# A change to a kernel

A Trainium2 kernel in Tile for eight cores. Each change is traced through the code before it is run; then its result is given, and at the end why.

## The inputs

From the reference program:

~~~python
D_MODEL = 2048
BATCH = 1
SEQ = 512
DEPTH = 2
CHUNK = 64
N_META = 16
D_A = D_MODEL // 2
CONV_WIDTH = 31
H_B = 8
DH_B = D_MODEL // (2 * H_B)
D_C = D_MODEL // 8
H_IDX = 16
D_IDX = 64
TOPK_MAX = 256
Q_BLOCK = 128
N_BUCKETS = 32
MAX_DISTANCE = 128
D_MIX_EVEN = D_A + H_B * DH_B
EVEN_SPLITS = (D_A, D_A, D_A, H_B * DH_B, D_C, H_B * DH_B, H_IDX * D_IDX, D_IDX, H_IDX)
P_EVEN = sum(EVEN_SPLITS)
H_C = 16
DK_C = D_MODEL // H_C
DV_C = D_MODEL // H_C
D_REC = H_C * DK_C
N_EVEN = (DEPTH + 1) // 2
N_ODD = DEPTH // 2
RMS_EPS = 1e-6
LN_EPS = 1e-5
NEG_INF = -1e30
kernel_name = 'chunk_causal_hybrid_conv_dsa_hgrn2'
_drawn_inputs = setup_float32
def setup_float32(seed: int = 0) -> dict:
    key = jax.random.key(0)
    ks = jax.random.split(key, 20)
    nrm = lambda k, shape, s: jax.random.normal(k, shape, jnp.float32) * s
    return {
        'x': nrm(ks[0], (BATCH, SEQ, D_MODEL), 1.0),
        'meta_tokens': nrm(ks[1], (N_META, D_MODEL), 1.0),
        'norm_gain': 1.0 + nrm(ks[2], (DEPTH, D_MODEL), 0.02),
        'final_norm_gain': 1.0 + nrm(ks[3], (D_MODEL,), 0.02),
        'rel_bias_table': nrm(ks[4], (N_BUCKETS, H_B), 0.5),
        'w_in_even': nrm(ks[5], (N_EVEN, D_MODEL, P_EVEN), D_MODEL ** -0.5),
        'conv_w': nrm(ks[6], (N_EVEN, CONV_WIDTH, D_A), CONV_WIDTH ** -0.5),
        'conv_b': nrm(ks[7], (N_EVEN, D_A), 0.01),
        'conv_ln_gain': 1.0 + nrm(ks[8], (N_EVEN, D_A), 0.02),
        'conv_ln_bias': nrm(ks[9], (N_EVEN, D_A), 0.01),
        'kv_norm_gain': 1.0 + nrm(ks[10], (N_EVEN, D_C), 0.02),
        'w_uk': nrm(ks[11], (N_EVEN, H_B, D_C, DH_B), D_C ** -0.5),
        'w_uv': nrm(ks[12], (N_EVEN, H_B, D_C, DH_B), D_C ** -0.5),
        'w_out_even': nrm(ks[13], (N_EVEN, D_MIX_EVEN, D_MODEL), D_MIX_EVEN ** -0.5),
        'w_in_odd': nrm(ks[14], (N_ODD, D_MODEL, 4 * D_REC), D_MODEL ** -0.5),
        'lb_logits': nrm(ks[15], (DEPTH, D_REC), 0.1),
        'rec_norm_gain': 1.0 + nrm(ks[16], (N_ODD, D_REC), 0.02),
        'w_out_odd': nrm(ks[17], (N_ODD, D_REC, D_MODEL), D_REC ** -0.5),
    }
def setup_float32(seed=0):
    import zlib
    import numpy as np
    out = dict(_drawn_inputs(seed))
    spreads = {}
    factors = {'norm_gain': 2.893,
     'final_norm_gain': 8.64,
     'conv_b': 8.0,
     'conv_ln_gain': 31.73,
     'conv_ln_bias': 58.231,
     'kv_norm_gain': 8.0,
     'lb_logits': 8.0,
     'rec_norm_gain': 25.773}
    for name, (base, spread) in spreads.items():
        noise = np.random.default_rng([zlib.crc32(name.encode()), seed]).standard_normal(out[name].shape)
        drawn = base * np.exp(spread * noise) if base else spread * noise
        out[name] = __import__('jax').numpy.asarray(drawn.astype(out[name].dtype))
    for name, factor in factors.items():
        out[name] = (out[name] * factor).astype(out[name].dtype)
    return out
def setup_inputs():
    return {k: jnp.asarray(v).astype(jnp.bfloat16) for k, v in setup_float32(0).items()}
~~~

## The kernel

This version passes the check below. Parts that the changes do not touch are left out, as marked.

~~~python
import math
import ml_dtypes
import numpy as np
import concourse.bass as bass
from concourse import mybir
BF = mybir.dt.bfloat16
F32 = mybir.dt.float32
ALU = mybir.AluOpType
ACT = mybir.ActivationFunctionType
AX = mybir.AxisListType
T = 528
D = 2048
NJ = 66
ALLAX = ("core_a", "core_b", "hbm")
NEG = -1.0e30
MARK = -3.0e38
VLEN = 656
HALF = ((0, 272), (272, 256))
def input_shard_spec():
    return {
        "conv_w": (None, None, ALLAX),
        "conv_b": (None, ALLAX),
        "conv_ln_gain": (None, ALLAX),
        "conv_ln_bias": (None, ALLAX),
# ... lines 25 to 31 left out
def _bucket(rel):
    nb, max_exact = 16, 8
    ret = np.where(rel > 0, nb, 0)
    n = np.abs(rel)
    nf = np.maximum(n, 1).astype(np.float32)
    large = max_exact + (
        np.log(nf / np.float32(max_exact)) / np.float32(math.log(128 / max_exact)) * np.float32(nb - max_exact)
    ).astype(np.int32)
    large = np.minimum(large, nb - 1)
    return ret + np.where(n < max_exact, n, large)
def _chunk(t):
    return np.where(t < 16, 0, 1 + (t - 16) // 64)
class _Consts:
    def __init__(self):
        self.cols = []
        self.at = {}
        self.n = 0
    def add(self, name, a):
        full = np.zeros((128, a.shape[1]), np.float32)
        full[: a.shape[0]] = a
        self.at[name] = (self.n, a.shape[0], a.shape[1])
        self.cols.append(full)
        self.n += a.shape[1]
    def array(self):
        return np.concatenate(self.cols, 1)
# ... lines 57 to 96 left out
def kernel(tc, ins, outs):
    nc = tc.nc
    G = [list(range(8))]
    pid = nc.partition_id()
    V, S, P, PE = nc.vector, nc.scalar, nc.gpsimd, nc.tensor
    dma = nc.sync.dma_start
# ... lines 103 to 106 left out
    vtab = nc.dram_tensor("vtab_own", [8, VLEN], BF)
    def dbg(name, ap, shape, dt):
        if not DBG:
            return
        d = nc.dram_tensor("dbg_" + name, shape, dt)
        dma(out=d[:], in_=ap)
# ... lines 113 to 116 left out
    wiv = ins["w_in_odd"][0].rearrange("(k p) n -> p k n", p=128)
    def gather(cc_pool_dst, src, pat):
        with tc.collective(replica_groups=G, shared_outs=[cc_pool_dst], sems=1) as cc:
            inc = cc.remote_dma_broadcast_einops(cc_pool_dst, src, remote_sem=cc.sems[0], repeat=pat)
            cc.wait_inc(cc.sems[0], inc, acquire=[cc_pool_dst])
    def a2a(dst, src):
        with tc.collective(replica_groups=G, shared_outs=[dst], sems=1) as cc:
            inc = cc.remote_dma_broadcast_einops(dst, src, remote_sem=cc.sems[0], rearrange="R p S f -> S p R f")
            cc.wait_inc(cc.sems[0], inc, acquire=[dst])
    per = tc.sbuf_pool(name="per", bufs=1)
    per_p = per.__enter__()
    ar_cm = tc.sbuf_pool(name="arena", bufs=1)
    ar = ar_cm.__enter__()
    def A(name, shape, dt, off):
        return ar.tile(shape, dt, name=name, offset=off)
# ... lines 132 to 135 left out
    def wide():
        return psw.tile([128, 2, 512], F32, name="wide", tag="wide")
    def one():
        return pso.tile([128, 512], F32, name="one", tag="one")
    def oneb():
        return pso.tile([128, 1024], BF, name="oneb", tag="one")
    cbt = per_p.tile([128, cb.n], BF, name="cbt")
    cft = per_p.tile([128, cf.n], F32, name="cft")
    def B(name, rows=None, lo=0, hi=None):
        o, r, n = cb.at[name]
        return cbt[: (rows or r), o + lo : o + (n if hi is None else hi)]
    def F(name, rows=None, lo=0, hi=None):
        o, r, n = cf.at[name]
        return cft[: (rows or r), o + lo : o + (n if hi is None else hi)]
    mh = per_p.tile([128, 8], F32, name="mh")
    pv = per_p.tile([128, 64], F32, name="pv")
    wout1 = per_p.tile([128, 16, 256], BF, name="wout1")
    win2 = [None] * 4
    h = per_p.tile([128, 2, T], F32, name="h")
    rh1 = per_p.tile([128, T], F32, name="rh1")
    rs1 = per_p.tile([128, 8], F32, name="rs1")
    hg = [per_p.tile([128, 2, n], BF, name=f"hg{i}") for i, (_, n) in enumerate(HALF)]
    def rstd_cols(ss, n, scale, eps, pool, nm, eng=None):
        v = pool.tile([128, 8], F32, name=nm + "_v")
        r = pool.tile([128, 8], F32, name=nm + "_r")
        (eng or V).tensor_scalar(v[:, :n], ss, scale, eps, ALU.mult, ALU.add)
        P.tensor_tensor(r[:, :n], v[:, :n], mh[:, :n], ALU.pow)
        return r
    def bcast_hl(cols, m, pool, nm):
        hl = pool.tile([128, m, 2], BF, name=f"{nm}_hl")
        V.tensor_copy(hl[:, :, 0], cols)
        V.tensor_tensor(hl[:, :, 1], cols, hl[:, :, 0], ALU.subtract)
        return hl
    def bcast_row(hl, m, pool, nm):
        pt = oneb()
        PE.transpose(pt[: 2 * m, :128], hl[:].rearrange("p a b -> p (a b)"), B("id"))
        rw = pool.tile([2 * m, 128], BF, name=f"{nm}_rw")
        S.copy(rw[:], pt[: 2 * m, :128])
        return rw
    def bcast_mm(dsts, rw, m):
        for j, o in enumerate(dsts):
            PE.matmul(o, B("pair", 2 * m, lo=j, hi=j + 1).to_broadcast([2 * m, 128]), rw[:, : o.shape[-1]], start=True, stop=True)
    def bcast(dsts, cols, m, pool, nm):
        bcast_mm(dsts, bcast_row(bcast_hl(cols, m, pool, nm), m, pool, nm), m)
    man = tc.manual_schedule()
    man.__enter__()
    with tc.sbuf_pool(name="l0", bufs=1) as l0:
        warm = l0.tile([1, 8], F32, name="warm")
        sso = l0.tile([128, 8], F32, name="sso")
        ub = l0.tile([128, 30 + T], BF, name="ub")
# ... lines 186 to 191 left out
        prow0 = l0.tile([16, 128], BF, name="prow0")
        prow = l0.tile([36, 128], BF, name="prow")
        prow2 = l0.tile([10, 128], BF, name="prow2")
        NP = {"g0": 0}
# ... lines 196 to 199 left out
        def prm(name, ap, rows, eng=nc.gpsimd):
            NP[name] = 16 + cur[0]
            if cur[0] < 36:
                eng.dma_start(out=prow[cur[0] : cur[0] + rows], in_=ap)
            else:
                eng.dma_start(out=prow2[cur[0] - 36 : cur[0] - 36 + rows], in_=ap)
            cur[0] += rows
# ... lines 207 to 211 left out
        def pc(name, i=0):
            return pv[:, NP[name] + i : NP[name] + i + 1]
# ... lines 214 to 217 left out
        for n in range(4):
            dma(out=xt[n][:], in_=x[128 * n : 128 * n + 128])
            if n == 0:
                nc.sync.dma_start(
                    out=xo[0:2], in_=meta.rearrange("(j r) d -> r j d", r=8)[bass.ds(pid, 1)].rearrange("a j d -> (a j) d")
                )
                nc.sync.dma_start(
                    out=xo[2:66], in_=x.rearrange("(j r) d -> r j d", r=8)[bass.ds(pid, 1)].rearrange("a j d -> (a j) d")
                )
            if n == 1:
                for q in range(2):
                    ks_ = slice(8 * q, 8 * q + 8)
                    dma(out=wqi[:, ks_], in_=w1v[:, ks_, bass.ds(pid * 128 + 5376, 128)])
        dma(out=mt[:], in_=meta[:, :])
        dma(out=wkw[:], in_=w1v[:, :, 6400:6480])
        wm = A("wm", [128, 5, 16, 128], BF, 112256)
        def load_wm(si):
            base = (0, 1024, 3072, 4352, 2048)[si]
            dma(out=wm[:, si], in_=w1v[:, :, bass.ds(pid * 128 + base, 128)])
        dma(out=cft[:], in_=cf_dram[:])
        load_wm(0)
# ... lines 239 to 241 left out
        prm("gf", ins["final_norm_gain"].rearrange("(k p) -> k p", p=128), 2, nc.sync)
        prm("g1", g0[1].rearrange("(r k p) -> r k p", r=8, p=128)[bass.ds(pid, 1)].rearrange("a k p -> (a k) p"), 2, nc.sync)
        wc = A("wc", [128, 16, 256], BF, 104064)
        def spin(n):
            po_ = one()
            for _ in range(n):
                PE.matmul(po_[:, :256], B("id"), cbt[:, 0:256], start=True, stop=True)
# ... lines 249 to 254 left out
        cwh = l0.tile([128, 31], F32, name="cwh")
        lnq = l0.tile([128, 2], F32, name="lnq")
# ... lines 257 to 259 left out
        xoT = l0.tile([128, 16, 66], BF, name="xoT")
# ... lines 261 to 267 left out
        def xtrans_half(n, half):
            pt = oneb()
            for k in range(8):
                kk = 8 * half + k
                PE.transpose(pt[:, 128 * k : 128 * k + 128], xt[n][:, 128 * kk : 128 * kk + 128], B("id"))
            dst = xT[:, 8 * half : 8 * half + 8, 16 + 128 * n : 144 + 128 * n]
            (S.copy if half == 0 else V.tensor_copy)(dst, pt[:].rearrange("p (a b) -> p a b", b=128))
        def xtrans(n):
            if n < 4:
                xtrans_half(n, 0)
                xtrans_half(n, 1)
            else:
                pt = oneb()
                for k in range(16):
                    PE.transpose(pt[:, 16 * k : 16 * k + 16], mt[:, 128 * k : 128 * k + 128], B("id", 16, hi=16))
                V.tensor_copy(xT[:, :, 0:16], pt[:, :256].rearrange("p (a b) -> p a b", b=16))
        gb_ = pv[:, 0:16].unsqueeze(2)
        rrall = l0.tile([128, 8], F32, name="rrall")
        dg = A("cdiag", [128, 31, 128], BF, 96128)
        def taps(lo, hi):
            for i in range(lo, hi):
                P.tensor_scalar(dg[:, i], B("id"), cwh[:, i : i + 1], 1.0, ALU.mult, ALU.mult)
        qbd = A("qbd", [128, 8, 2, 128], BF, 4096)
        gbc = gb_.to_broadcast([128, 16, 128])
        xog = l0.tile([128, 16, 66], BF, name="xog")
# ... lines 293 to 314 left out
        def qi_mm(half, hls=(0, 1)):
            if 0 in hls:
                pqs[half] = one()
            pq = pqs[half]
            t0 = 16 + 256 * half
            for hl in hls:
                for k in range(16):
                    PE.matmul(
                        pq[:, :256], wqi_hl[:, hl, k], xT[:, k, t0 : t0 + 256], start=(hl == 0 and k == 0), stop=(hl == 1 and k == 15)
                    )
        qsend = A("qsend", [128, 8, 2, 64], BF, 0)
        def qi_out(half):
            js = slice(32 * half, 32 * half + 32)
            pqv = pqs[half][:, :256].rearrange("p (j r) -> p r j", r=8)
            S.copy(qsend[:, :, 0, js], pqv)
            V.tensor_tensor(qsend[:, :, 1, js], pqv, qsend[:, :, 0, js], ALU.subtract)
        xn = A("xn", [128, 16, T], BF, 79232)
        def norm(k0, k1):
            for k in range(k0, k1):
                if k % 4 == 3:
                    S.activation(xn[:, k], xT[:, k], ACT.Copy, scale=pc("g0", k))
                else:
                    V.tensor_scalar(xn[:, k], xT[:, k], pc("g0", k), None, ALU.mult)
# ... lines 338 to 349 left out
        def project(si, halves=(0, 1), o=None, ks=range(16)):
            o = o or wide()
            for half in halves:
                for k in ks:
                    PE.matmul(
                        o[:, half, :264], wm[:, si, k], xn[:, k, 264 * half : 264 * half + 264], start=(k == 0), stop=(k == 15)
                    )
            return o
        def v2(ap):
            return ap.rearrange("p (a b) -> p a b", a=2)
        def scaled(dst, o):
            V.tensor_tensor(v2(dst), o[:, :, :264], v2(rh0[:]), ALU.mult)
        kw = l0.tile([66, 80], F32, name="kw")
        kn = l0.tile([66, 64], F32, name="kn")
        khl = l0.tile([66, 2, 2, 64], BF, name="khl")
        kmine = l0.tile([128, 132], BF, name="kmine")
# ... lines 366 to 370 left out
        wev = l0.tile([66, 2, 8], F32, name="wev")
# ... lines 372 to 383 left out
        rh0 = l0.tile([128, T], F32, name="rh0")
        tv = l0.tile([128, T], F32, name="tv", tag="tf32", bufs=2)
        kall = l0.tile([128, 8, 132], BF, name="kall")
        wsg = l0.tile([128, 8], F32, name="wsg")
        wab = l0.tile([128, 8], F32, name="wab")
        with tc.collective(replica_groups=G, shared_outs=[kall[:], qrecv[:], rrall[:]], sems=3) as cc:
            i2 = cc.remote_dma_broadcast_einops(rrall[:], rso[:, 0:1], remote_sem=cc.sems[2], repeat="R p f -> S p (R f)")
            cc.wait_inc(cc.sems[2], i2, acquire=[rrall[:]])
            i0 = cc.remote_dma_broadcast_einops(
                qrecv[:], qsend[:].rearrange("p a b c -> p a (b c)"), remote_sem=cc.sems[0], rearrange="R p S f -> S p R f"
            )
            i1 = cc.remote_dma_broadcast_einops(kall[:], kmine[:], remote_sem=cc.sems[1], repeat="R p f -> S p R f")
            P.tensor_copy(wc[:, 0, 0:1], kmine[:, 0:1])
            P.tensor_copy(cbt[:, 266:267], kmine[:, 0:1])
            P.tensor_copy(wm[:, 2, 0, 0:1], kmine[:, 0:1])
            cc.wait_inc(cc.sems[0], i0, acquire=[qrecv[:]])
            cc.wait_inc(cc.sems[1], i1, acquire=[kall[:]])
        rr0_hl = bcast_hl(rrall[:], 8, l0, "rr0")
        pgv = project(0, (0,))
# ... lines 403 to 412 left out
        tab = l0.tile([32, 8], BF, name="tab")
# ... lines 414 to 416 left out
        wuk = l0.tile([128, 2, 128], BF, name="wuk")
# ... lines 418 to 421 left out
        wuv = l0.tile([128, 8, 2, 128], BF, name="wuv")
# ... lines 423 to 427 left out
        def load_win(si):
            dma(out=win2[si][:], in_=wiv[:, :, bass.ds(pid * 256 + 2048 * si, 256)])
        V.tensor_scalar(wsg[:], pw[:, :8], 0.0, 2.0, ALU.is_ge, ALU.mult)
        V.tensor_scalar(wsg[:], wsg[:], -1.0, None, ALU.add)
        V.tensor_tensor(wab[:], pw[:, :8], wsg[:], ALU.mult)
        project(0, (1,), pgv, range(8, 16))
        th = l0.tile([128, T], F32, name="th", tag="tf32", bufs=2)
# ... lines 435 to 467 left out
        m8 = l0.tile([128, 128], F32, name="m8")
        def topk_rounds(lo, hi):
            for it in range(lo, hi):
                a = work[it % 2] if it else score
                b_ = work[(it + 1) % 2]
                V.max(out=m8[:, 8 * it : 8 * it + 8], in_=a[:])
                if it < 15:
                    V.match_replace(out=b_[:], in_to_replace=m8[:, 8 * it : 8 * it + 8], in_values=a[:], imm_value=MARK)
# ... lines 476 to 484 left out
        craw = l0.tile([66, 256], F32, name="craw")
        ssc = l0.tile([128, 8], F32, name="ssc")
        junk2 = l0.tile([66, 256], BF, name="junk2")
# ... lines 488 to 491 left out
        cn = l0.tile([66, 256], BF, name="cn")
        S.copy(h[:], xT[:, bass.ds(pid * 2, 2)])
        S.activation(cn[:], craw[:], ACT.Copy, scale=rsc[:66, 0:1])
        pb0, pb1 = one(), one()
        PE.matmul(pb0[:8, :512], tab[:], B("onehot", hi=512), start=True, stop=True)
        PE.matmul(pb1[:8, : VLEN - 512], tab[:], B("onehot", lo=512), start=True, stop=True)
        vt = l0.tile([8, VLEN], BF, name="vt")
# ... lines 499 to 501 left out
        WB = [144 + 128 * b for b in range(4)]
        bst = [A(f"bst{b}", [128, WB[b] + 8], BF, 27200 + (0, 320, 896, 1728)[b]) for b in range(4)]
        bias = [l0.tile([128, WB[b]], BF, name=f"bias{b}") for b in range(4)]
        bstm = l0.tile([16, 24], BF, name="bstm")
        biasm = l0.tile([16, 16], BF, name="biasm")
        def vap(j0, nj, w):
            return bass.AP(vtab, 520 - 8 * j0, [[VLEN, 8], [-8, nj], [1, w]])
# ... lines 509 to 511 left out
        def conv_half(half):
            for i in range(31):
                PE.matmul(pcv[:, half, :264], dg[:, i], ub[:, i + 264 * half : i + 264 * half + 264], start=(i == 0), stop=(i == 30))
        qT = l0.tile([128, T], BF, name="qT")
# ... lines 516 to 518 left out
        wukT = l0.tile([128, 256], BF, name="wukT")
# ... lines 520 to 522 left out
        cmine = l0.tile([128, 132], BF, name="cmine")
# ... lines 524 to 530 left out
        call = l0.tile([128, 8, 132], BF, name="call")
        with tc.collective(replica_groups=G, shared_outs=[call[:]], sems=1) as cc:
            inc = cc.remote_dma_broadcast_einops(call[:], cmine[:], remote_sem=cc.sems[0], repeat="R p f -> S p R f")
            cc.wait_inc(cc.sems[0], inc, acquire=[call[:]])
        cT = A("cT", [128, 2, T], BF, 8192)
        cv = call[:].rearrange("p r (a j) -> p a j r", a=2)
# ... lines 537 to 546 left out
        qlat = A("qlat", [128, 8, 132], BF, 24032)
        with tc.collective(replica_groups=G, shared_outs=[qlat[:]], sems=1) as cc:
            inc = cc.remote_dma_broadcast_einops(
                qlat[:], gsend[:].rearrange("p a b c -> p a (b c)"), remote_sem=cc.sems[0], rearrange="R p S f -> S p R f"
            )
            P.tensor_copy(win2[1][:, 0, 0:1], gsend[:, 0, 0, 0:1])
            cc.wait_inc(cc.sems[0], inc, acquire=[qlat[:]])
        load_win(1)
        for a in range(2):
            S.copy(cT[:, a].rearrange("p (j r) -> p j r", r=8), cv[:, a])
        conv_half(1)
        uc = l0.tile([128, T], BF, name="uc")
        uq = l0.tile([128, T], BF, name="uq")
        S.activation(v2(uc[:]), pcv[:, :, :264], ACT.Identity, bias=pc("cb"))
        S.activation(uq[:], uc[:], ACT.Square)
        stt = l0.tile([128, 10], F32, name="stt")
        P.memset(stt[:], 0.0)
        ga = l0.tile([128, T], BF, name="ga")
        tga = l0.tile([128, T], BF, name="tga")
# ... lines 566 to 575 left out
        lbd = per_p.tile([128, 2], F32, name="lbd")
        V.tensor_tensor(lbd[:], pv[:, NP["lb"] : NP["lb"] + 2], pv[:, NP["lb"] + 2 : NP["lb"] + 4], ALU.subtract)
        lbt = per_p.tile([128, 2], F32, name="lbt")
        S.activation(lbt[:], lbd[:], ACT.Tanh, scale=0.5)
        fsc = per_p.tile([128, 2], F32, name="fsc")
        fbi = per_p.tile([128, 2], F32, name="fbi")
        fmn = per_p.tile([128, 2], F32, name="fmn")
# ... lines 583 to 588 left out
        thr = l0.tile([128, 1], F32, name="thr")
        cand = l0.tile([128, 128], F32, name="cand")
# ... lines 591 to 593 left out
        nm = l0.tile([128, 264], BF, name="nm")
        V.scalar_tensor_tensor(nm[:], score[:], thr[:], B("causal"), ALU.is_lt, ALU.max)
        cs = A("cs", [128, 5, 256], BF, 10304)
        def latent_rows(n0, n1):
            for n in range(n0, n1):
                rows = min(128, T - 128 * n)
                pt = oneb()
                for a in range(2):
                    PE.transpose(pt[:rows, 128 * a : 128 * a + 128], cT[:, a, 128 * n : 128 * n + rows], B("id"))
                S.copy(cs[:rows, n], pt[:rows, :256])
# ... lines 604 to 616 left out
        sta = l0.tile([128, 8, 10], F32, name="sta")
        for b in range(4):
            P.tensor_copy(bias[b][:], bst[b][:, bass.ds(7 - pid, WB[b])])
        P.tensor_copy(biasm[:], bstm[:, bass.ds(7 - pid, 16)])
        with tc.collective(replica_groups=G, shared_outs=[sta[:]], sems=1) as cc:
            inc = cc.remote_dma_broadcast_einops(sta[:], stt[:], remote_sem=cc.sems[0], repeat="R p f -> S p R f")
            P.tensor_copy(win2[0][:, 0, 0:1], stt[:, 0:1])
            P.tensor_copy(win2[2][:, 0, 0:1], stt[:, 0:1])
            cc.wait_inc(cc.sems[0], inc, acquire=[sta[:]])
        load_win(0)
        load_win(2)
        def norm_stats():
            sts = l0.tile([128, 10], F32, name="sts")
            V.tensor_reduce(sts[:], sta[:].rearrange("p r n -> p n r"), AX.X, ALU.add)
            V.tensor_scalar(sts[:], sts[:], 1.0 / 1024, None, ALU.mult)
            mu2 = l0.tile([128, 5], F32, name="mu2")
            V.tensor_tensor(mu2[:], sts[:, 0:5], sts[:, 0:5], ALU.mult)
            V.tensor_tensor(mu2[:], sts[:, 5:10], mu2[:], ALU.subtract)
            V.tensor_scalar(mu2[:], mu2[:], 0.0, None, ALU.max)
            return sts, rstd_cols(mu2[:], 5, 1.0, 1e-5, l0, "rln")
        lnx = l0.tile([128, T], F32, name="lnx", tag="tf32", bufs=2)
        lns = l0.tile([128, T], BF, name="lns")
        amine = l0.tile([128, T], BF, name="amine")
        aall = A("aall", [128, 8, T], BF, 96128)
        def norm_cols(sts, rln):
            rm = l0.tile([128, 10], F32, name="rm")
            V.tensor_copy(rm[:, 0:5], rln[:, :5])
            V.tensor_tensor(rm[:, 5:10], sts[:, 0:5], rln[:, :5], ALU.mult)
            return bcast_hl(rm[:], 10, l0, "ln")
        def norm_apply(rw):
            prm_, p16 = wide(), one()
            pr2, pm2 = prm_[:, 0], prm_[:, 1]
            dst = [p16[:, :16]] + [pr2[:, 128 * n : 128 * n + 128] for n in range(4)]
            dst += [p16[:, 16:32]] + [pm2[:, 128 * n : 128 * n + 128] for n in range(4)]
            bcast_mm(dst, rw, 10)
            for t0, n_, pa_, pb_ in ((16, 512, pr2, pm2), (0, 16, p16[:, :16], p16[:, 16:32])):
                tsl = slice(t0, t0 + n_)
                V.tensor_tensor(lnx[:, tsl], uc[:, tsl], pa_, ALU.mult)
                V.tensor_tensor(lnx[:, tsl], lnx[:, tsl], pb_, ALU.subtract)
            P.tensor_scalar(lnx[:], lnx[:], lnq[:, 0:1], lnq[:, 1:2], ALU.mult, ALU.add)
        def norm_post():
            S.activation(lns[:], lnx[:], ACT.Tanh, scale=2.0)
            V.scalar_tensor_tensor(lns[:], lns[:], 1.0, lnx[:], ALU.add, ALU.mult)
        def amine_():
            V.tensor_tensor(amine[:], lns[:], ga[:], ALU.mult)
        oT = A("oT", [128, 2, 8, 66], BF, 58240)
        pend = {}
        def geom(b):
            return (16, 16, biasm) if b < 0 else (128, WB[b], bias[b])
        def att_qk(b, bank):
            rows, W, bs = geom(b)
            pieces = [(0, W)] if W <= 512 else [(0, 264), (264, 264)]
            for i, (s0, w) in enumerate(pieces):
                o = bank[:rows, i, :w]
                for a in range(2):
                    PE.matmul(o, qpk[:, a, b if b >= 0 else 4, :rows], cT[:, a, s0 : s0 + w], start=(a == 0), stop=False)
                PE.matmul(o, B("id", rows, hi=rows), bs[:rows, s0 : s0 + w], start=False, stop=(b < 0))
            pend[b] = (bank, pieces)
        def att_mask(b):
            rows, W, bs = geom(b)
            bank, pieces = pend[b]
            for i, (s0, w) in enumerate(pieces) if b >= 0 else ():
                for hf in range(2):
                    PE.matmul(
                        bank[:rows, i, :w].rearrange("p (j r) -> p j r", r=8)[:, :, 4 * hf : 4 * hf + 4],
                        B(f"sel{hf}", lo=128 * b, hi=128 * b + 128),
                        nm[:].rearrange("p (r j) -> p j r", r=4)[:, s0 // 8 : (s0 + w) // 8],
                        start=False,
                        stop=(hf == 1),
                    )
        def att_exp(b):
# ... lines 688 to 691 left out
            mx = l0.tile([128, 1], F32, name="mx", bufs=3)
            V.tensor_reduce(mx[:rows], lv, AX.XY, ALU.max, negate=True)
            pr = l0.tile([128, W], BF, name=f"pr{b}")
            sm = l0.tile([128, 1], F32, name="sm", bufs=5)
# ... lines 696 to 699 left out
        def att_scale(b):
            rows, W, pr, sm = pend[b]
            rr = l0.tile([128, 1], F32, name="rr", bufs=2)
            V.reciprocal(rr[:rows], sm[:rows])
            V.tensor_scalar(pr[:rows, :W], pr[:rows, :W], rr[:rows], None, ALU.mult)
        def att_t(b):
            rows, W, pr, sm = pend[b]
            ns = (W + 127) // 128
            pt = oneb()
            for n in range(ns):
                w = min(128, W - 128 * n)
                PE.transpose(pt[:w, 128 * n : 128 * n + rows], pr[:rows, 128 * n : 128 * n + w], B("id", rows, hi=rows))
            pT = l0.tile([128, 5, 128], BF, name="pT", bufs=5)
            if ns > 1:
                S.copy(pT[:, : ns - 1, :rows], pt[:, : 128 * (ns - 1)].rearrange("p (a b) -> p a b", b=128)[:, :, :rows])
            V.tensor_copy(pT[:16, ns - 1, :rows], pt[:16, 128 * (ns - 1) : 128 * (ns - 1) + rows])
            pend[b] = (rows, W, ns, pT)
# ... lines 717 to 734 left out
        JH = ((0, 34), (34, 32))
        ball = [A(f"ball{i}", [128, 8, 8 * nj], BF, (104576, 83456)[i]) for i, (_, nj) in enumerate(JH)]
        bmine = [l0.tile([128, 8, nj], BF, name=f"bmine{i}") for i, (_, nj) in enumerate(JH)]
        def att_out(i):
            j0, nj = JH[i]
            pbo = one()
            for hh in range(8):
                for a in range(2):
                    PE.matmul(
                        pbo[:, nj * hh : nj * hh + nj], wuv[:, hh, a], oT[:, a, hh, j0 : j0 + nj], start=(a == 0), stop=(a == 1)
                    )
            V.scalar_tensor_tensor(
                bmine[i][:], pbo[:, : 8 * nj].rearrange("p (h j) -> p h j", h=8), 0.5, gbr[:, :, j0 : j0 + nj], ALU.mult, ALU.mult
            )
# ... lines 749 to 762 left out
        gbz = l0.tile([128, T], F32, name="gbz", tag="tf32", bufs=2)
        gbt = l0.tile([128, T], BF, name="gbt")
# ... lines 765 to 797 left out
        gbr = A("gbr", [128, 8, 66], BF, 26144)
        with tc.collective(replica_groups=G, shared_outs=[gbr[:], aall[:]], sems=2) as cc:
            i1 = cc.remote_dma_broadcast_einops(gbr[:], gbs[:], remote_sem=cc.sems[1], rearrange="R p S f -> S p R f")
            i0 = cc.remote_dma_broadcast_einops(aall[:], amine[:], remote_sem=cc.sems[0], repeat="R p f -> S p R f")
            cc.wait_inc(cc.sems[1], i1, acquire=[gbr[:]])
            cc.wait_inc(cc.sems[0], i0, acquire=[aall[:]])
        wout2 = A("wout2", [128, 16, 256], BF, 30208)
        with tc.collective(replica_groups=G, shared_outs=[ball[0][:], ball[1][:]], sems=2) as cc:
            incs = []
            for i, bs_ in enumerate(((0, 1, -1), (2, 3))):
# ... lines 808 to 812 left out
                incs.append(
                    cc.remote_dma_broadcast_einops(
                        ball[i][:], bmine[i][:].rearrange("p a b -> p (a b)"), remote_sem=cc.sems[i], repeat="R p f -> S p R f"
                    )
                )
            for i in range(2):
                cc.wait_inc(cc.sems[i], incs[i], acquire=[ball[i][:]])
        hsum = A("hsum", [128, 2, T], BF, 79232)
        hallp = [A("hall0", [128, 8, 2, 272], BF, 112256), A("hall1", [128, 8, 2, 256], BF, 120960)]
        NST = (3, 2)
        hsa = [per_p.tile([128, 8, NST[i]], F32, name=f"hsa{i}") for i in range(2)]
        hst = [per_p.tile([128, NST[i]], F32, name=f"hst{i}") for i in range(2)]
# ... lines 825 to 839 left out
        def y_post(i):
            t0, n = HALF[i]
            for a in range(2):
                V.tensor_tensor(h[:, a, t0 : t0 + n], pys[i][:, a, :n], h[:, a, t0 : t0 + n], ALU.add)
                S.activation(hg[i][:, a], h[:, a, t0 : t0 + n], ACT.Copy, scale=pc("g1", a))
            for a in range(2):
                S.activation(hsum[:, a, t0 : t0 + n], h[:, a, t0 : t0 + n], ACT.Square)
        def y_stats(i):
            pss = one()
            for q, (c0, w) in enumerate(((0, 16), (16, 128), (144, 128)) if i == 0 else ((272, 128), (400, 128))):
                for a in range(2):
                    PE.matmul(pss[:w, q : q + 1], hsum[:, a, c0 : c0 + w], B("ones", hi=1), start=(a == 0), stop=(a == 1))
            if i == 0:
                V.tensor_copy(hst[0][:16, 0:1], pss[:16, 0:1])
                V.tensor_copy(hst[0][:, 1:3], pss[:, 1:3])
            else:
                V.tensor_copy(hst[1][:], pss[:, 0:2])
        def y_send(i, between):
            with tc.collective(replica_groups=G, shared_outs=[hallp[i][:], hsa[i][:]], sems=2) as cc:
                i1 = cc.remote_dma_broadcast_einops(hallp[i][:], hg[i][:], remote_sem=cc.sems[1], repeat="R p a f -> S p R a f")
                between()
                i0 = cc.remote_dma_broadcast_einops(hsa[i][:], hst[i][:], remote_sem=cc.sems[0], repeat="R p f -> S p R f")
                cc.wait_inc(cc.sems[1], i1, acquire=[hallp[i][:]])
                cc.wait_inc(cc.sems[0], i0, acquire=[hsa[i][:]])
        def y_rstd(i):
            c0 = (0, 3)[i]
            n = NST[i]
            hsr = per_p.tile([128, n], F32, name=f"hsr{i}")
            V.tensor_reduce(hsr[:], hsa[i][:].rearrange("p r n -> p n r"), AX.X, ALU.add)
            hsv = per_p.tile([128, n], F32, name=f"hsv{i}")
            V.tensor_scalar(hsv[:], hsr[:], 1.0 / D, 1e-6, ALU.mult, ALU.add)
            P.tensor_tensor(rs1[:, c0 : c0 + n], hsv[:], mh[:, :n], ALU.pow)
# ... lines 872 to 874 left out
        def mid0():
            y_mm(1, 0)
            y_stats(0)
            y_mm(1, 1)
            y_post(1)
        y_send(0, mid0)
        y_rstd(0)
    with tc.sbuf_pool(name="l1", bufs=1) as l1:
        LT = (272, 256)
        X0 = (16, 0)
        CH = ((1, 2), (3, 4))
        N = 256
        bcs = [A("bc0", [128, 2, 272], F32, 96128), A("bc1", [128, 2, 257], F32, 98304)]
        kks = [A("kk0", [128, 2, 272], BF, 100416), A("kk1", [128, 2, 256], BF, 101504)]
        qqs = [A("qq0", [128, 2, 272], BF, 102528), A("qq1", [128, 2, 256], BF, 103616)]
        ggs = [A("gg0", [128, 2, 272], BF, 104640), A("gg1", [128, 2, 256], BF, 105728)]
        vvs = [A(f"vv{c}", [128, 256], BF, 106752 + 512 * c) for c in range(5)]
        h2s = [A(f"h2{i}", [128, 2, 256], F32, (38400, 58240)[i]) for i in range(2)]
        zfs = [A(f"zg{i}f", [128, 2, 256], BF, 60288 + 1024 * i) for i in range(2)]
        sq2 = [A("sq20", [128, 2, 256], BF, 40448), l1.tile([128, 2, 256], BF, name="sq21")]
        osend = [l1.tile([128, 2, 256], BF, name=f"osend{i}") for i in range(2)]
        oall = [A("oall0", [128, 8, 512], BF, 0)]
        falls = [A("fall0", [128, 8, 512], BF, 16384)]
        PIECE = {n: 1024 * j for j, n in enumerate(("qin", "kst", "xl64", "xl32", "xl16", "ql", "kl", "ks"))}
        def pt_(nm, i):
            return A(f"{nm}{i}", [128, 2, N], BF, 79232 + 8192 * i + PIECE[nm])
        def b_(i):
            return bcs[i][:, :, 16:272] if i == 0 else bcs[i][:, :, 1:257]
        def prev_(i):
            lo = 15 if i == 0 else 0
            return bcs[i][:, :, lo : lo + 256].rearrange("p h (c l) -> p h c l", l=128)[:, :, :, 0:1]
        def k_(i):
            return kks[i][:, :, X0[i] : X0[i] + N]
        def q_(i):
            return qqs[i][:, :, X0[i] : X0[i] + N]
        def seg(i, si, hd, o):
            n = LT[i]
            for k in range(16):
                PE.matmul(
                    o[:, hd], win2[si][:, k, 128 * hd : 128 * hd + 128], hallp[i][:, k // 2, k % 2], start=(k == 0), stop=(k == 15)
                )
        def seg_tile(i):
            return wide()[:, :, : LT[i]]
        def rows(i, between):
# ... lines 919 to 922 left out
            pa = one()
            dst = [pa[:, 0:128], pa[:, 128:256]]
            if i == 0:
                dst = [pa[:, 256:272]] + dst
            bcast_mm(dst, rw, m)
            t0 = HALF[i][0]
            if i == 0:
# ... lines 930 to 932 left out
        def scale_tokens(i, o):
            t0, n = HALF[i]
            z = l1.tile([128, 2, n], F32, name=f"z{i}", tag="z", bufs=4)
            V.tensor_tensor(z[:], o, rh1[:, t0 : t0 + n].unsqueeze(1).to_broadcast([128, 2, n]), ALU.mult)
            return z
        def tanh_of(i, z):
            th_ = l1.tile([128, 2, LT[i]], BF, name=f"th{i}", tag="th", bufs=3)
            S.activation(th_[:], z[:], ACT.Tanh)
            return th_
        def silu_q(i, z, th_):
            V.scalar_tensor_tensor(qqs[i][:], th_[:], 1.0, z[:], ALU.add, ALU.mult)
        def silu_g(i, z, th_):
            V.scalar_tensor_tensor(ggs[i][:], th_[:], 1.0, z[:], ALU.add, ALU.mult)
        def forget(i, z):
            n = LT[i]
            S.activation(z[:], z[:], ACT.Tanh)
            for hd in range(2):
                V.tensor_scalar(z[:, hd], z[:, hd], fsc[:, hd : hd + 1], fbi[:, hd : hd + 1], ALU.mult, ALU.add)
            P.tensor_scalar(kks[i][:], z[:], -1.0, 1.0, ALU.mult, ALU.add)
            lf = l1.tile([128, 2, n], F32, name=f"lf{i}")
            S.activation(lf[:], z[:], ACT.Ln)
            return lf
        def running(i, lf):
            if i == 1:
                V.tensor_copy(bcs[1][:, :, 0:1], bcs[0][:, :, 271:272])
            for hd in range(2):
                o = bcs[i][:, hd] if i == 0 else bcs[i][:, hd, 1:257]
                V.tensor_tensor_scan(
                    o, lf[:, hd], lf[:, hd], 0.0 if i == 0 else bcs[1][:, hd, 0:1], ALU.add, ALU.bypass
                )
        def seg_v(c):
            i = 0 if c < 3 else 1
            rows_, c0 = (16, 0) if c == 0 else (128, (0, 16, 144, 0, 128)[c])
            pvv = one()
            for k in range(16):
                PE.matmul(
                    pvv[:rows_, :256], hallp[i][:, k // 2, k % 2, c0 : c0 + rows_], win2[2][:, k], start=(k == 0), stop=(k == 15)
                )
            S.activation(vvs[c][:rows_], pvv[:rows_, :256], ACT.Copy, scale=rs1[:rows_, c : c + 1])
        fac = [dict(), dict()]
        def dtile(i):
            return l1.tile([128, 2, N], F32, name=f"dl{i}", tag="dl", bufs=4)
        def etile(i, nm):
            return l1.tile([128, 2, N], BF, name=f"{nm}{i}", tag="e", bufs=7)
        def level_exp(i, L, eng):
            d = dtile(i)
            bl = b_(i).rearrange("p h (n l) -> p h n l", l=2 * L)
            ref = bl[:, :, :, L - 1 : L].to_broadcast([128, 2, N // (2 * L), L])
            dv = d[:].rearrange("p h (n l) -> p h n l", l=2 * L)
            eng.tensor_tensor(dv[:, :, :, :L], ref, bl[:, :, :, :L], ALU.subtract)
            eng.tensor_tensor(dv[:, :, :, L:], bl[:, :, :, L:], ref, ALU.subtract)
            e = etile(i, "el")
            S.activation(e[:], d[:], ACT.Exp)
            fac[i][L] = e
        def level_mul(i, L):
            e = fac[i][L]
            xl = pt_(f"xl{L}", i)
            ev, xv, kv_, qv_ = (t.rearrange("p h (n l) -> p h n l", l=2 * L) for t in (e[:], xl[:], k_(i), q_(i)))
            V.tensor_tensor(xv[:, :, :, :L], ev[:, :, :, :L], kv_[:, :, :, :L], ALU.mult)
            V.tensor_tensor(xv[:, :, :, L:], ev[:, :, :, L:], qv_[:, :, :, L:], ALU.mult)
            fac[i][L] = (xl, xl)
# ... lines 994 to 1007 left out
        def leaf_mul(i):
            e1, e2 = fac[i]["e"]
            ql, kl = pt_("ql", i), pt_("kl", i)
            V.tensor_tensor(ql[:], q_(i), e1[:], ALU.mult)
            V.tensor_tensor(kl[:], k_(i), e2[:], ALU.mult)
            fac[i]["leaf"] = (kl, ql)
        def carry_exp(i, eng):
# ... lines 1015 to 1032 left out
            dd_ = l1.tile([128, 2, 2], F32, name=f"dd_{i}")
            eng.tensor_tensor(dd_[:].unsqueeze(3)[:, :, :nk], last[:, :, :nk], prev_(i)[:, :, :nk], ALU.subtract)
            dec = l1.tile([128, 2, 2], F32, name=f"dec{i}")
            S.activation(dec[:, :, :nk], dd_[:, :, :nk], ACT.Exp)
            fac[i]["eq"], fac[i]["ek"], fac[i]["dec"] = eq, ek, dec
            if i == 0:
                dm = l1.tile([128, 2, 16], F32, name="dm")
                eng.tensor_tensor(dm[:], bcs[0][:, :, 15:16].to_broadcast([128, 2, 16]), bcs[0][:, :, 0:16], ALU.subtract)
                em = l1.tile([128, 2, 16], BF, name="em")
                S.activation(em[:], dm[:], ACT.Exp)
                fac[0]["em"] = em
        def carry_mul(i):
            qin = pt_("qin", i)
            V.tensor_tensor(qin[:], q_(i), fac[i]["eq"][:], ALU.mult)
            fac[i]["qin"] = qin
        kmt = l1.tile([128, 2, 16], BF, name="km")
        kms = l1.tile([16, 256], BF, name="kms")
        def keys_mul(i):
            n = (256, 128)[i]
            kst = pt_("kst", i)
            V.tensor_tensor(kst[:, :, :n], k_(i)[:, :, :n], fac[i]["ek"][:, :, :n], ALU.mult)
            if i == 0:
                V.tensor_tensor(kmt[:], kks[0][:, :, 0:16], fac[0]["em"][:], ALU.mult)
            fac[i]["kst"] = kst
# ... lines 1057 to 1074 left out
        def states(i):
# ... lines 1076 to 1089 left out
            for c in cs_:
                new = l1.tile([128, 256], F32, name="state", bufs=2)
# ... lines 1092 to 1100 left out
                s_b = l1.tile([128, 256], BF, name=f"s_b{c}")
# ... lines 1102 to 1104 left out
        LV = (("lv64", 64), ("lv32", 32), ("lv16", 16), ("leaf", "leaf"))
        ams = [dict(), dict()]
        def scores(i):
            for nm_, key in LV:
# ... lines 1109 to 1115 left out
                am = l1.tile([128, 512], BF, name=f"am_{nm_}")
# ... lines 1117 to 1125 left out
        def values(i):
            pos[i] = [one(), one(), one()]
            for hd in range(2):
                po = pos[i][hd]
                hs_ = slice(128 * hd, 128 * hd + 128)
                for ci in range(2):
                    c = CH[i][ci]
                    tt = slice(128 * ci, 128 * ci + 128)
                    o = slice(256 * hd + 128 * ci, 256 * hd + 128 * ci + 128)
                    PE.matmul(po[:, tt], sb[c][:, hs_], fac[i]["qin"][:, hd, tt], start=True, stop=False)
                    for li, (nm_, key) in enumerate(LV):
                        PE.matmul(po[:, tt], vvs[c][:, hs_], ams[i][key][:, o], start=False, stop=(li == 3))
                o2s[hd] = l1.tile([128, 256], BF, name="o2", bufs=2)
                S.activation(o2s[hd][:], po[:, :256], ACT.Square)
        def sums(i, hd):
            for ci in range(2):
                PE.matmul(
                    pos[i][2][:, 2 * hd + ci : 2 * hd + ci + 1],
                    o2s[hd][:, 128 * ci : 128 * ci + 128],
                    B("ones", hi=1),
                    start=True,
                    stop=True,
                )
        rvs = [l1.tile([128, 4], F32, name=f"rv{i}") for i in range(2)]
        ros = [l1.tile([128, 4], F32, name=f"ro{i}") for i in range(2)]
        ons = l1.tile([128, 2, 256], F32, name="on")
        def rms_a(i, h0, h1):
            c = slice(2 * h0, 2 * h1)
            V.tensor_scalar(rvs[i][:, c], pos[i][2][:, c], 1.0 / 128, 1e-6, ALU.mult, ALU.add)
            P.tensor_tensor(ros[i][:, c], rvs[i][:, c], mh[:, c], ALU.pow)
            for hd in range(h0, h1):
                V.scalar_tensor_tensor(
                    ons[:, hd], ggs[i][:, hd, X0[i] : X0[i] + 256], pc("rg", hd), pos[i][hd][:, :256], ALU.mult, ALU.mult
                )
        def rms_row(i, h0, h1):
            m = 2 * (h1 - h0)
            nm_ = f"ro{i}{h0}"
            return bcast_row(bcast_hl(ros[i][:, 2 * h0 : 2 * h1], m, l1, nm_), m, l1, nm_)
        def rms_b(i, rw):
            pr_ = one()
            bcast_mm([pr_[:, 128 * j : 128 * j + 128] for j in range(4)], rw, 4)
            for hd in range(2):
                V.tensor_tensor(osend[i][:, hd], ons[:, hd], pr_[:, 256 * hd : 256 * hd + 256], ALU.mult)
        outv = out.rearrange("(n p) (r c) -> n p r c", p=128, r=8)
        st4 = [l1.tile([128, 2], F32, name=f"st4{i}") for i in range(2)]
        st4a = [l1.tile([128, 8, 2], F32, name=f"st4a{i}") for i in range(2)]
        fins = [l1.tile([128, 2, 256], BF, name=f"fin{i}") for i in range(2)]
        oallh = [A(f"oallh{a}", [128, 8, 256], BF, 8192 + 4096 * a) for a in range(2)]
        fallq = [A(f"fallq{q}", [128, 8, 256], BF, 62336 + 4096 * q) for q in range(2)]
        py2 = {}
        def y2_mm(i, a, ks):
            if ks[0] == 0:
                py2[i, a] = wide()[:, 0] if i == 0 else one()
            for k in ks:
                src_ = oall[0][:, k // 2, 256 * (k % 2) : 256 * (k % 2) + 256] if i == 0 else oallh[k % 2][:, k // 2]
                PE.matmul(
                    py2[i, a][:, :256], wout2[:, k, 128 * a : 128 * a + 128], src_, start=(k == 0), stop=(k == 15)
                )
        def y2_post(i, a):
            t0 = 16 + 256 * i
            V.tensor_tensor(h2s[i][:, a], py2[i, a][:, 0:256], h[:, a, t0 : t0 + 256], ALU.add)
            S.activation(zfs[i][:, a], h2s[i][:, a], ACT.Copy, scale=pc("gf", a))
            S.activation(sq2[i][:, a], h2s[i][:, a], ACT.Square)
        def y2_rows(i):
            pt = oneb()
            for q in range(2):
                for a in range(2):
                    PE.transpose(
                        pt[:, 256 * q + 128 * a : 256 * q + 128 * a + 128], zfs[i][:, a, 128 * q : 128 * q + 128], B("id")
                    )
            S.copy(fins[i][:].rearrange("p a b -> p (a b)"), pt[:, :512])
            ps = one()
            for q in range(2):
                for a in range(2):
                    PE.matmul(
                        ps[:, q : q + 1], sq2[i][:, a, 128 * q : 128 * q + 128], B("ones", hi=1), start=(a == 0), stop=(a == 1)
                    )
            V.tensor_copy(st4[i][:], ps[:, :2])
        def final_rstd(i):
            s4 = l1.tile([128, 2], F32, name=f"s4{i}")
            V.tensor_reduce(s4[:], st4a[i][:].rearrange("p r n -> p n r"), AX.X, ALU.add)
            return rstd_cols(s4[:], 2, 1.0 / D, 1e-6, l1, f"rsf{i}")
        def final(i, rsf, q):
            f = falls[0][:, :, 256 * q : 256 * q + 256] if i == 0 else fallq[q][:]
            V.tensor_scalar(f, f, rsf[:, q : q + 1], None, ALU.mult)
            dma(out=outv[2 * i + q], in_=f)
        of = seg_tile(0)
        seg(0, 1, 0, of)
        rows(0, lambda: seg(0, 1, 1, of))
        def gate1():
            P.tensor_copy(win2[3][:, 0, 0:1], hg[1][:, 0, 0:1])
            y_stats(1)
        y_send(1, gate1)
        load_win(3)
        oq = seg_tile(0)
        seg(0, 0, 0, oq)
        seg(0, 0, 1, oq)
        running(0, forget(0, scale_tokens(0, of)))
        y_rstd(1)
        P.tensor_copy(wout2[:, 0, 0:1], hsa[1][:, 0, 0:1])
        dma(out=wout2[:], in_=ins["w_out_odd"][0].rearrange("(k p) n -> p k n", p=128))
        zq = scale_tokens(0, oq)
        thq = tanh_of(0, zq)
# ... lines 1229 to 1274 left out
        seg_v(4)
        rw = rms_row(0, 0, 2)
        silu_q(1, zq1, thq1)
        state_keys(1)
        rms_b(0, rw)
        gather(oall[0][:], osend[0][:].rearrange("p a b -> p (a b)"), "R p f -> S p R f")
        level_mul(1, 64)
        leaf_mul(1)
        level_mul(1, 32)
        level_mul(1, 16)
        carry_mul(1)
        og1 = seg_tile(1)
        seg(1, 3, 0, og1)
        states(1)
        scores(1)
        seg(1, 3, 1, og1)
        zg1 = scale_tokens(1, og1)
        thg1 = tanh_of(1, zg1)
        silu_g(1, zg1, thg1)
        KA, KB = range(0, 16, 2), range(1, 16, 2)
        def o_send(a):
            return cc.remote_dma_broadcast_einops(
                oallh[a][:], osend[1][:, a], remote_sem=cc.sems[a], repeat="R p f -> S p R f"
            )
        with tc.collective(replica_groups=G, shared_outs=[st4a[0][:], st4a[1][:], falls[0][:], oallh[0][:], oallh[1][:], fallq[0][:], fallq[1][:]], sems=7) as cc:
            values(1)
            y2_mm(0, 0, range(0, 4))
            sums(1, 0)
            sums(1, 1)
            rms_a(1, 0, 2)
            y2_mm(0, 0, range(4, 16))
            rw1 = rms_row(1, 0, 2)
            y2_mm(0, 1, range(0, 4))
            rms_b(1, rw1)
            y2_post(0, 0)
            ia = o_send(0)
            ib = o_send(1)
            y2_mm(0, 1, range(4, 16))
            y2_post(0, 1)
            cc.wait_inc(cc.sems[0], ia, acquire=[oallh[0][:]])
            y2_rows(0)
            y2_mm(1, 0, KA)
            i0 = cc.remote_dma_broadcast_einops(st4a[0][:], st4[0][:], remote_sem=cc.sems[2], repeat="R p f -> S p R f")
            i1 = cc.remote_dma_broadcast_einops(
                falls[0][:], fins[0][:].rearrange("p a b -> p (a b)"), remote_sem=cc.sems[3], repeat="R p f -> S p R f"
            )
            cc.wait_inc(cc.sems[1], ib, acquire=[oallh[1][:]])
            y2_mm(1, 1, KA)
            y2_mm(1, 0, KB)
            y2_post(1, 0)
            cc.wait_inc(cc.sems[2], i0, acquire=[st4a[0][:]])
            rsf0 = final_rstd(0)
            cc.wait_inc(cc.sems[3], i1, acquire=[falls[0][:]])
            y2_mm(1, 1, KB)
            y2_post(1, 1)
            final(0, rsf0, 0)
            y2_rows(1)
            i0 = cc.remote_dma_broadcast_einops(st4a[1][:], st4[1][:], remote_sem=cc.sems[6], repeat="R p f -> S p R f")
            iq = [
                cc.remote_dma_broadcast_einops(fallq[q][:], fins[1][:, q], remote_sem=cc.sems[4 + q], repeat="R p f -> S p R f")
                for q in range(2)
            ]
            final(0, rsf0, 1)
            cc.wait_inc(cc.sems[6], i0, acquire=[st4a[1][:]])
            rsf1 = final_rstd(1)
            cc.wait_inc(cc.sems[4], iq[0], acquire=[fallq[0][:]])
            final(1, rsf1, 0)
            cc.wait_inc(cc.sems[5], iq[1], acquire=[fallq[1][:]])
        final(1, rsf1, 1)
    man.__exit__(None, None, None)
    pso_cm.__exit__(None, None, None)
    psw_cm.__exit__(None, None, None)
    ar_cm.__exit__(None, None, None)
    per.__exit__(None, None, None)
DBG = False
~~~

## The check

Each version is built for the chip and then run in the instruction-level simulator with its race detector on. The run must end, and the outputs must be finite and agree with the reference within bounds. A version can fail by a data race, a semaphore race, a deadlock, NaN or inf, wrong values, a read of memory that it has not written, or a refusal by the build. The simulator fills memory that was never written with NaN and refuses most reads of bytes that still belong to an earlier tile. Tile gives a tile its slot at its first write; tiles of one tag take their slots in the order in which the code first writes them, while other ready work may be reordered; a deadlock over slots is found when the kernel is built. The race detector takes semaphore waits and drains, with what follows from them, as order. Queue order serves between TensorE's matmuls and transposes, except in the row-tile case below; on another engine it does not order a compute instruction's write after an earlier compute instruction's read, whatever the distance. It also counts as data races, when nothing orders them, two engines on one PSUM bank and 32-partition quadrant, reads included; two matmuls from different row tiles of one tiling mode into one bank and quadrant; and two Pool instructions in which different Q7 cores both read or both write the same 16 partitions, the cores being counted from each operand's start partition. A wait on an engine's compute instruction covers its earlier compute instructions. Most reads of SBUF or PSUM bytes last written under another tensor's name are refused, padding included.

## Change 1, to the kernel above

~~~diff
--- before.py
+++ after.py
@@ -2,6 +2,7 @@
 import ml_dtypes
 import numpy as np
 import concourse.bass as bass
+from concourse.libnrt import PhysicalAddress, get_dma_mask_from_physical, logical_to_physical_core_id
 from concourse import mybir
 BF = mybir.dt.bfloat16
 F32 = mybir.dt.float32
@@ -1291,6 +1292,21 @@
         zg1 = scale_tokens(1, og1)
         thg1 = tanh_of(1, zg1)
         silu_g(1, zg1, thg1)
+        def to_first(cc, sends):
+            for arm in tc.SwitchCoreId([mybir.EngineType.Pool]):
+                rank = arm.logical % 8
+                peers = [
+                    PhysicalAddress.from_phys(logical_to_physical_core_id(arm.logical - rank + r, arm.node_id_4), node_id=arm.node_id_4)
+                    for r in range(8)
+                ]
+                masks = [get_dma_mask_from_physical(p.phys, peers[0].phys) for p in peers]
+                for dst, src, sem in sends:
+                    cc.remote_dma(
+                        dst[:, rank], src, remote_sem=sem, pid=peers[0].pnc, routing_id=peers[0].rid, dma_engine_mask=masks[rank]
+                    )
+                if rank == 0:
+                    for dst, src, sem in sends:
+                        cc.wait_inc(sem, sum(bin(m).count("1") for m in masks), acquire=[dst[:]])
         KA, KB = range(0, 16, 2), range(1, 16, 2)
         def o_send(a):
             return cc.remote_dma_broadcast_einops(
@@ -1315,31 +1331,23 @@
             y2_rows(0)
             y2_mm(1, 0, KA)
             i0 = cc.remote_dma_broadcast_einops(st4a[0][:], st4[0][:], remote_sem=cc.sems[2], repeat="R p f -> S p R f")
-            i1 = cc.remote_dma_broadcast_einops(
-                falls[0][:], fins[0][:].rearrange("p a b -> p (a b)"), remote_sem=cc.sems[3], repeat="R p f -> S p R f"
-            )
+            to_first(cc, [(falls[0], fins[0][:].rearrange("p a b -> p (a b)"), cc.sems[3])])
             cc.wait_inc(cc.sems[1], ib, acquire=[oallh[1][:]])
             y2_mm(1, 1, KA)
             y2_mm(1, 0, KB)
-            y2_post(1, 0)
             cc.wait_inc(cc.sems[2], i0, acquire=[st4a[0][:]])
             rsf0 = final_rstd(0)
-            cc.wait_inc(cc.sems[3], i1, acquire=[falls[0][:]])
+            y2_post(1, 0)
             y2_mm(1, 1, KB)
+            final(0, rsf0, 0)
             y2_post(1, 1)
-            final(0, rsf0, 0)
             y2_rows(1)
             i0 = cc.remote_dma_broadcast_einops(st4a[1][:], st4[1][:], remote_sem=cc.sems[6], repeat="R p f -> S p R f")
-            iq = [
-                cc.remote_dma_broadcast_einops(fallq[q][:], fins[1][:, q], remote_sem=cc.sems[4 + q], repeat="R p f -> S p R f")
-                for q in range(2)
-            ]
+            to_first(cc, [(fallq[q], fins[1][:, q], cc.sems[4 + q]) for q in range(2)])
             final(0, rsf0, 1)
             cc.wait_inc(cc.sems[6], i0, acquire=[st4a[1][:]])
             rsf1 = final_rstd(1)
-            cc.wait_inc(cc.sems[4], iq[0], acquire=[fallq[0][:]])
             final(1, rsf1, 0)
-            cc.wait_inc(cc.sems[5], iq[1], acquire=[fallq[1][:]])
         final(1, rsf1, 1)
     man.__exit__(None, None, None)
     pso_cm.__exit__(None, None, None)
~~~

### Trace

**Step 1. The hunks, in order.**
- Import hunk: adds `PhysicalAddress`, `get_dma_mask_from_physical` and `logical_to_physical_core_id`. No buffer is touched.
- New `to_first(cc, sends)`: inside a switch over cores on the Pool engine, one `cc.remote_dma` per send, addressed to `peers[0]`, into `dst[:, rank]`. A wait with `acquire=[dst[:]]` sits under `if rank == 0:`.
- Half 0: the broadcast of `fins[0]` into `falls[0]` on `cc.sems[3]` becomes `to_first`. The wait on `cc.sems[3]` after `final_rstd(0)` is removed.
- Order: `y2_post(1, 0)` moves behind `final_rstd(0)`, and `final(0, rsf0, 0)` moves ahead of `y2_post(1, 1)`.
- Half 1: the two broadcasts into `fallq[0]` and `fallq[1]` on `cc.sems[4]` and `cc.sems[5]` become one `to_first` with two sends. Both waits before the `final(1, ...)` calls are removed.
- `sems=7` and `shared_outs` are unchanged.

**Step 2. Shapes and indices of the sends.** `falls[0]` is `[128, 8, 512]`, so `dst[:, rank]` is `[128, 512]`. The source `fins[0][:].rearrange("p a b -> p (a b)")` is `[128, 512]`, also BF. For half 1, `fallq[q][:, rank]` is `[128, 256]` and `fins[1][:, q]` is `[128, 256]`.
- Rank 0 fills row 0, rank 3 fills row 3 and rank 7 fills row 7, so the eight writes are disjoint and cover the destination.
- Both sides are SBUF, which DMA can reach; no PSUM operand is involved. The shapes match.

**Step 3. Semaphore counts.** Could rank 0 wait for a number that is never reached, or one reached too soon? Rank r sends with `dma_engine_mask=masks[rank]`. The wait is `sum(bin(m).count("1") for m in masks)`, the engines of all eight masks. If each engine named by a mask adds one at completion, eight sends give exactly that sum.

The Trainium skill's DMA page says that each participating engine's last descriptor is a strongly ordered +1 landing after that engine's data, and that only the full count means all has landed. The wait is for the full sum, so early increments from another sender cannot meet it. `cc.sems[3]`, `[4]` and `[5]` each serve one destination and are distinct from `sems[2]` and `[6]`. How `remote_dma` counts is not printed, so this closes only on its evident convention.

**Step 4. Can rank 0's earlier wait block its peers?** Rank 0 now waits for `sems[3]` inside `to_first`, before it waits for `sems[1]`.
- A peer's send of `fins[0]` needs its `y2_rows(0)`. That needs `y2_post(0, 0)` and `y2_post(0, 1)`, which read `oall[0]`, gathered before this collective.
- The wait on `sems[0]` ahead of it needs rank 0's `o_send(0)`. Rank 0 issues `ia`, `ib` and the `st4a[0]` broadcast before the switch.
- In half 1, a peer's `fins[1]` needs `oallh[0]` and `oallh[1]`, both sent earlier.

No peer needs anything that rank 0 issues after its blocked wait. The cycle does not form.

**Step 5. The moved lines.** `final_rstd(0)` reads `st4a[0]` after `cc.wait_inc(cc.sems[2], i0, ...)`, which is kept. `y2_post(1, 0)` reads `py2[1, 0]`, whose last matmuls, `y2_mm(1, 0, KB)`, still precede it.

`py2[1, 0]` and `py2[1, 1]` were both first written in the KA calls, so the order of first writes in tag `one` is unchanged. `final_rstd` and `final` take no PSUM tile, so no new slot wait appears. `final(0, rsf0, 0)` touches columns 0 to 255 of `falls[0]`, and the later `final(0, rsf0, 1)` touches 256 to 511. `y2_mm(1, 1, KB)` writes neither. Nothing here breaks.

**Step 6. Who writes `falls[0]` before `final` reads it?** `final` is not inside the switch, so all eight cores run
`f = falls[0][:, :, 256 * q : 256 * q + 256] if i == 0 else fallq[q][:]` and `V.tensor_scalar(f, f, rsf[:, q : q + 1], None, ALU.mult)`.
- Rank 0: eight remote writes land in its `falls[0]`, and the arm waits with acquire. The read is covered.
- Rank 3: its arm sends its row to `peers[0]`. The `if rank == 0` body is absent. Nothing writes rank 3's own `falls[0]`: no peer addresses it, and its own send goes to core 0.
- Rank 7: the same as rank 3.

In the version before, `remote_dma_broadcast_einops(... repeat="R p f -> S p R f")` filled every core's copy. The removed call was the only printed writer of `falls[0]` on cores 1 to 7. The in-place `tensor_scalar` there takes as input bytes that no core wrote under the name `fall0`.

**Step 7. What those bytes hold.** `A("fall0", [128, 8, 512], BF, 16384)` spans 16384 to 24576 in the arena. The printed tile `qlat` starts at 24032 and has 8 * 132 * 2 = 2112 bytes, reaching 26144. It therefore overlaps the last 544 bytes of `fall0`, which are the tail of the row for rank 7: columns 240 to 511 of `falls[0][:, 7]`. `qlat` was written on every core by its own collective.

So on cores 1 to 7, `final(0, rsf0, 0)` reads columns 240 to 255 of row 7 over bytes last written as `qlat`, unless an omitted tile covers them later. Either way the writer's name is not `fall0`. The rest of the range is another earlier tile's data or never-written NaN.

**Step 8. Does `shared_outs` count as a write?** `falls[0][:]` is listed there, but listing it moves no data and nothing acquires it on cores 1 to 7. Even if the builder took the list or rank 0's arm as a write, the bytes on core 3 would remain old ones. The check reads actual memory, so the builder's view does not close the question.

**Step 9. `fallq`.** `fallq[0]` spans 62336 to 66432 and `fallq[1]` spans 66432 to 70528. Their only writers are the two sends to `peers[0]`, so cores 1 to 7 read them unwritten in `final(1, rsf1, 0)` and `final(1, rsf1, 1)`. This is the same defect, met later.

**Step 10. Outputs.** `dma(out=outv[2 * i + q], in_=f)` also runs on every core. Cores 1 to 7 would store garbage over token rows 0 to 511. Even a check that looked only at core 0's output would still see the refused reads if it simulates all eight cores.

**Step 11. Forecast.** Counts, shapes, waiting order and the moved lines hold up on rank 0. The builder's treatment of the per-core switch, and of a wait present in one arm only, is not printed and leaves some room for a refusal at build. The fault that follows on every schedule is that cores 1 to 7 run `final` on `falls[0]`, which only core 0 receives. The first one met should be the read in `final(0, rsf0, 0)` of bytes belonging to an earlier tile; NaN or wrong outputs would come only behind it.

Verdict before the run: it reads memory that it has not written, or goes out of bounds (chance of passing: 21 in 100).

### Result

The version read memory that it had not written, or went out of bounds.

~~~text
concourse.bass_interp.WorkerFailure: Worker process crashed during simulation: 2 (exit code 1), 3 (exit code 1), 4 (exit code 1), 5 (exit code 1), 6 (exit code 1), 7 (exit code 1), 8 (exit code 1)
Worker 2 raised RuntimeError: Attempt to read data for sbuf tensor fall0_1501 (id: 202) accessed memory that's potentially conflicting with
- xo_141 (line 132, id: 22)
- rl7_693 (line 132, id: 79)
- score_716 (line 132, 
~~~

## Trying a fix

Step 6 found this fault: workers 2 to 8 are ranks 1 to 7, `fall0_1501` is their `falls[0]`, and `xo_141`, `rl7_693` and `score_716` are earlier tiles; the list is cut. The repair tried here confines `final`, `fallq` reads included, to rank 0.

~~~diff
--- before.py
+++ after.py
@@ -1209,6 +1209,8 @@
         def final(i, rsf, q):
             f = falls[0][:, :, 256 * q : 256 * q + 256] if i == 0 else fallq[q][:]
-            V.tensor_scalar(f, f, rsf[:, q : q + 1], None, ALU.mult)
-            dma(out=outv[2 * i + q], in_=f)
+            for arm in tc.SwitchCoreId([mybir.EngineType.Pool]):
+                if arm.logical % 8 == 0:
+                    P.tensor_scalar(f, f, rsf[:, q : q + 1], 1.0, ALU.mult, ALU.mult)
+                    nc.gpsimd.dma_start(out=outv[2 * i + q], in_=f)
         of = seg_tile(0)
         seg(0, 1, 0, of)
~~~

Only the receiving rank then reads `falls[0]` and `fallq`, and both instructions in its arm belong to Pool, the one engine the switch names. Rank 0's Pool may wait there for its peers, which need nothing that it sends later. The main risks are a check that reads `out` on ranks 1 to 7, now unwritten there, and a builder that refuses arms without instructions or an ordinary DMA inside an arm. Chance of passing: 58 in 100.

The patched version passed the check.

The pass confirms that `final` confined to rank 0 is accepted, with arms left empty elsewhere; the patched version was not run on a chip. It cures the fault for `falls[0]` and `fallq` alike, and keeps the sends to one core. That "workers 2 to 8 are ranks 1 to 7" is likely, not printed. The pass suggests that the unwritten `out` of the other ranks is not compared. `final` gives up VectorE and the sync queue for Pool, which may wait there on rank 0. The try's "which need nothing that it sends later" goes too far: the peers' `final_rstd(1)` reads `st4a[1]`, whose share from rank 0 is sent after `final(0, rsf0, 0)`. It holds for the peers' sends into `falls[0]`, which come before that read, so no cycle forms.

## Why change 1 failed

The deciding rule is the check's: most reads of SBUF or PSUM bytes last written under another tensor's name are refused, the `tensor_scalar` read in `final` included. Before the change, `remote_dma_broadcast_einops` with `repeat="R p f -> S p R f"` filled the destination on every core, and that was the protection for a `final` that all eight cores run. By the code, the failing version on a chip would give rank 0 its right rows and make the other cores store garbage, which does no harm only if their output goes unused (not run).

The trace in hindsight. Step 6 decided it: `falls[0]` has a writer on rank 0 alone.

Step 4 is false in "Rank 0 now waits for `sems[3]` inside `to_first`" and "its blocked wait": `wait_inc` executes nothing by default and holds no engine, so there is no such wait. "No peer needs anything that rank 0 issues after its blocked wait" is too wide as well: the peers' `final_rstd(1)` needs rank 0's later send of `st4[1]`. The sends that rank 0 waits for do not need it, so the no-cycle conclusion stands. The same holds for "The wait on `sems[0]` ahead of it" in step 4 and for "the arm waits with acquire" in step 6: later accesses to the acquired buffers wait, in the failing version the read in `final` after the join. Step 4 also says that the `y2_post` calls "read `oall[0]`"; `y2_mm(0, ...)` reads it, and `y2_post` reads `py2` and `h`.

Step 8's "nothing acquires it on cores 1 to 7" is false: a read after the join waits for the largest arm count, padded there, yet no data arrives.

Step 3's one increment per masked engine was a guess. Step 11's doubt about a wait in one arm is settled: the build accepted it.

To carry over. When a broadcast to all cores becomes a send to one, check every later read of the destination that still runs on all cores: the others need bytes written there under that tile's name, or must not read it.
